# A change to a kernel

A Trainium2 kernel in Tile. Each change is traced through the code before it is run; then its result is given, and at the end why.

## The inputs

From the reference program:

~~~python
D_MODEL = 1024
BATCH = 1
SEQ = 512
DEPTH = 1
CTX_LEN = 256
GRID_W = 64
ROPE_BASE = 10000.0
NORM_EPS = 1e-6
DA_HEADS = 4
DA_QK_DIM = 64
DA_V_DIM = 2 * DA_QK_DIM
DA_WIDTH = DA_HEADS * DA_V_DIM
Q_BLOCK = 128
GLA_HEADS = 4
GLA_K_DIM = 64
GLA_V_DIM = 128
GLA_WIDTH = GLA_HEADS * GLA_V_DIM
GLA_GATE_RANK = 16
GLA_GATE_TAU = 16.0
GLA_CHUNK = 64
MIX_WIDTH = DA_WIDTH + GLA_WIDTH
IN_PROJ_SIZES = (DA_HEADS * 2 * DA_QK_DIM, DA_HEADS * 2 * DA_QK_DIM, DA_WIDTH,
                 GLA_HEADS * GLA_K_DIM, GLA_HEADS * GLA_K_DIM, GLA_WIDTH, GLA_WIDTH,
                 GLA_GATE_RANK, GLA_GATE_RANK)
IN_PROJ_DIM = sum(IN_PROJ_SIZES)
N_GROUPS = 4
EXPERTS_PER_GROUP = 8
N_EXPERTS = N_GROUPS * EXPERTS_PER_GROUP
TOP_K = 2
EXPERT_HIDDEN = 512
DISPATCH_BLOCK = 128
DEPTH_2 = 2
N_BRANCHES = 3
NA_HEADS = 8
NA_HEAD_DIM = 64
NA_WIDTH = NA_HEADS * NA_HEAD_DIM
NA_WIN_H = 8
NA_WIN_W = 16
GM_GROUPS = 4
GM_CHUNK = 128
GM_GROUP_DIM = 128
MLA_HEADS = 8
MLA_Q_RANK = 256
def setup_inputs(seed=0):
    out = dict(first_inputs(seed))
    for name, value in second_inputs(seed + 1).items():
        if name != "x":
            out[name + "_2"] = value
    return out
def setup_inputs(seed=0):
    import zlib
    import numpy as np
    out = dict(_drawn_inputs(seed))
    spreads = {}
    factors = {'norm_mix_g': 7.044,
     'norm_ffn_g': 3.747,
     'da_lambda': 8.0,
     'da_subln_g': 8.0,
     'gla_gate_b': 5.829,
     'gla_norm_g': 8.0,
     'router_group_b': 8.0,
     'router_expert_b': 7.042,
     'final_norm_g': 2.71,
     'ctx_2': 3.259,
     'g_norm1_2': 8.0,
     'g_norm2_2': 4.594,
     'na_q_gain_2': 8.0,
     'na_k_gain_2': 8.0,
     'na_rpb_2': 34.104,
     'gm_ln_g_2': 8.0,
     'gm_ln_b_2': 8.0,
     'gm_b_s_2': 8.0,
     'mla_cq_gain_2': 8.0,
     'mla_ckv_gain_2': 8.0,
     'mla_q_gain_2': 8.0,
     'mla_k_gain_2': 8.0}
    for name, (base, spread) in spreads.items():
        noise = np.random.default_rng([zlib.crc32(name.encode()), seed]).standard_normal(out[name].shape)
        drawn = base * np.exp(spread * noise) if base else spread * noise
        out[name] = jnp.asarray(drawn.astype(out[name].dtype))
    for name, factor in factors.items():
        out[name] = (out[name] * factor).astype(out[name].dtype)
    return out
~~~

## The kernel

This version passes the check below. Parts that the changes do not touch are left out, as marked.

~~~python
import math
from contextlib import ExitStack, contextmanager
import concourse.bass as bass
import concourse.tile as tile
from concourse import mybir
from concourse._compat import with_exitstack
F32 = mybir.dt.float32
F32R = mybir.dt.float32r
I32 = mybir.dt.int32
AF = mybir.ActivationFunctionType
OP = mybir.AluOpType
AX = mybir.AxisListType
P = 128
D = 1024
KD = 8
EPS = 1e-6
NE = 32
CAP = 64
LAMBDA_INIT = 0.8 - 0.6 * math.exp(-0.3 * 0)
class Heap:
    def __init__(self, tc, st, tag, n2, n3, nw):
        self.pool = st.enter_context(tc.tile_pool(name="heap" + tag, bufs=1))
        self.n2, self.n3, self.nw = n2, n3, nw
    def t2(self, name, dt=F32):
        return self.pool.tile([P, 512], dt, name=name, tag="t2", bufs=self.n2)
    def t3(self, name, dt=F32):
        return self.pool.tile([P, 768], dt, name=name, tag="t3", bufs=self.n3)
    def w8(self, name, dt=F32):
        return self.pool.tile([P, 2048], dt, name=name, tag="w8", bufs=self.nw)
    def many(self, count, n, name, dt=F32):
        per = 512 // n
        out = []
        for i in range(0, count, per):
            t = self.t2(f"{name}{i}", dt)
            out += [t[:, j * n:(j + 1) * n] for j in range(min(per, count - i))]
        return out
class Gen:
    def __init__(self, ctx, tc, A, out, parts):
        self.ctx, self.tc, self.nc, self.A, self.out, self.parts = ctx, tc, tc.nc, A, out, parts
        self.cp = ctx.enter_context(tc.tile_pool(name="consts", bufs=1))
        self.sp = ctx.enter_context(tc.tile_pool(name="smalls", bufs=1))
        self.pm = ctx.enter_context(tc.tile_pool(name="psum", bufs=1, space=bass.MemoryType.PSUM))
        self.uid = 0
    def nm(self, s):
        self.uid += 1
        return f"{s}_{self.uid}"
    def mm(self, name="mm"):
        return self.pm.tile([P, 512], F32, name=self.nm(name), tag="mm", bufs=4)
    def dd(self, name="dd"):
        return self.pm.tile([P, 1024], F32, name=self.nm(name), tag="dd", bufs=2)
    def small(self, n, name="s", dt=F32, bufs=6):
        return self.sp.tile([P, n], dt, name=self.nm(name), tag=f"{name}{n}", bufs=bufs)
    def const(self, name, shape=None, dt=F32):
        src = self.A[name]
        t = self.cp.tile(list(src.shape) if shape is None else shape, dt, name=name + "_sb")
        self.nc.sync.dma_start(t, src)
        return t
    def copy_act(self, out, in_, scale=1.0):
        self.nc.scalar.activation(out, in_, AF.Copy, scale=scale)
    def split(self, hi, lo, src):
        self.nc.scalar.activation(hi, src, AF.Copy)
        self.nc.vector.tensor_tensor(lo, src, hi.bitcast(F32), op=OP.subtract)
    def load_split(self, src, name="w"):
        raw = self.H.w8(self.nm(name + "r"))
        self.nc.sync.dma_start(raw, src)
        hi, lo = self.H.w8(self.nm(name + "h"), F32R), self.H.w8(self.nm(name + "l"), F32R)
        self.split(hi, lo, raw)
        return hi, lo
    def mm3(self, out, pairs):
        mm, n = self.nc.tensor.matmul, len(pairs)
        for i, ((ah, al), (bh, bl)) in enumerate(pairs):
            mm(out, ah, bh, start=i == 0, stop=False)
            mm(out, ah, bl, start=False, stop=False)
            mm(out, al, bh, start=False, stop=i == n - 1)
    def rsqrt(self, out, ss, inv_n, tmp):
        nc = self.nc
        v, y, t = tmp
        nc.vector.tensor_scalar(v, ss, inv_n, EPS, op0=OP.mult, op1=OP.add)
        nc.scalar.activation(y, v, AF.Ln)
        nc.scalar.activation(y, y, AF.Exp, scale=-0.5)
        nc.vector.tensor_tensor(t, y, y, op=OP.mult)
        nc.vector.scalar_tensor_tensor(t, t, -0.5, v, op0=OP.mult, op1=OP.mult)
        nc.vector.scalar_tensor_tensor(out, t, 1.5, y, op0=OP.add, op1=OP.mult)
    def rsqrt_s(self, ss, cols, inv_n):
        r = self.small(cols, "rs")
        self.rsqrt(r, ss, inv_n, [self.small(cols, "rst") for _ in range(3)])
        return r
    def sumsq(self, tiles, n):
        nc = self.nc
        ps = self.mm("ss")
        for i, x in enumerate(tiles):
            sq = self.H.t2(self.nm("sq"))[:, :n]
            if i % 2:
                nc.vector.tensor_tensor(sq, x, x, op=OP.mult)
            else:
                nc.scalar.activation(sq, x, AF.Square)
            nc.tensor.matmul(ps[:, :n], self.ones, sq, start=i == 0, stop=i == len(tiles) - 1)
        return ps[:, :n]
    def rms_bcast(self, tiles, n, inv_n):
        ss = self.sumsq(tiles, n)
        r = self.H.t2(self.nm("r"))[:, :n]
        self.rsqrt(r, ss, inv_n, [self.H.t2(self.nm("rt"))[:, :n] for _ in range(3)])
        return r
    def norm_mod(self, xs, a, b, n, name, parts=True):
        nc = self.nc
        r = self.rms_bcast(xs, n, 1.0 / D)
        if parts:
            hi, lo = self.H.many(KD, n, name + "h", F32R), self.H.many(KD, n, name + "l", F32R)
        else:
            full = self.H.many(KD, n, name)
        for k in range(KD):
            t = self.H.t2(self.nm("nt"))[:, :n]
            nc.vector.tensor_tensor(t, xs[k], r, op=OP.mult)
            h = self.H.t2(self.nm("nh"))[:, :n] if parts else full[k]
            nc.scalar.activation(h, t, AF.Identity, bias=b[:, k:k + 1], scale=a[:, k:k + 1])
            if parts:
                self.split(hi[k], lo[k], h)
        return (hi, lo) if parts else full
    def load_x(self, src, n, name):
        xs = self.H.many(KD, n, name)
        for k in range(KD):
            self.nc.sync.dma_start(xs[k], src[k])
        return xs
    def mods(self, cc, w, b, n_groups=3, name="mod"):
# ... lines 125 to 131 left out
        s = self.cp.tile([P, KD, 32], F32, name=name + "s")
# ... lines 133 to 135 left out
        bt = self.cp.tile([P, 48], F32, name=name + "b")
        nc.sync.dma_start(bt, b)
        mod = self.cp.tile([P, 48, 2], F32, name=name)
        for g in range(n_groups):
# ... lines 140 to 149 left out
            for q in range(4):
                nc.tensor.transpose(pt[:, q * P:(q + 1) * P], sb[:, q * P:(q + 1) * P], self.ident)
            nc.vector.tensor_tensor(
                mod[:, g * 16:(g + 1) * 16, :].rearrange("p (j q) c -> p j q c", j=4),
                pt.rearrange("p (q j x) -> p j q x", q=4, j=4)[:, :, :, 0:2],
                bt[:, g * 16:(g + 1) * 16].rearrange("p (j q) -> p j q", j=4)[:, :, :, None].to_broadcast([P, 4, 4, 2]),
                op=OP.add)
        return mod
    def gain1(self, g, mod, sc, c, name):
        t = self.cp.tile([P, KD], F32, name=name)
        self.nc.vector.scalar_tensor_tensor(t, mod[:, sc * 8:sc * 8 + 8, c], 1.0, g, op0=OP.add, op1=OP.mult)
        return t
    def col(self, mod, i, c, name):
        t = self.cp.tile([P, KD], F32, name=name)
        self.nc.vector.tensor_copy(t, mod[:, i * 8:i * 8 + 8, c])
        return t
    def rows(self, ps, h, tok, w, n=256, off=0):
        wk = [(w[0][:, k * 256 + off:k * 256 + off + n], w[1][:, k * 256 + off:k * 256 + off + n]) for k in range(KD)]
        self.mm3(ps, [((tok(h[0][k]), tok(h[1][k])), wk[k]) for k in range(KD)])
    def colsT(self, ps, w, m, h, nk=KD, width=256):
        ws = [tuple(x[:, k * width + m * P:k * width + m * P + P] for x in w) for k in range(nk)]
        self.mm3(ps, [(ws[k], (h[0][k], h[1][k])) for k in range(nk)])
    def tr(self, out, in_):
        k = in_.shape[0]
        self.nc.tensor.transpose(out, in_, self.ident[:k, :k])
    def run(self):
        nc, tc = self.nc, self.tc
        self.ident = self.const("c_ident")
        self.ones = self.cp.tile([P, P], F32, name="ones")
        nc.vector.memset(self.ones, 1.0)
        dram = self.ctx.enter_context(tc.tile_pool(name="dram", bufs=1, space=bass.MemoryType.DRAM))
        self.xs_dram = [dram.tile([KD, P, 512], F32, name=f"xres{i}") for i in range(3)]
        self.ctx_dram = [dict(kna=dram.tile([2, 4, P, 256], F32, name=f"kna{i}"), vna=dram.tile([2, P, 512], F32, name=f"vna{i}"),
                              kml=dram.tile([2, 8, 96, 256], F32, name=f"kml{i}"), vml=dram.tile([2, P, 512], F32, name=f"vml{i}"))
                         for i in range(2)]
        self.v_dram = [dram.tile([512, 512], F32, name=f"vloc{i}") for i in range(2)]
        self.xctx_dram = dram.tile([KD, P, 256], F32, name="xctx")
        self.Xd = dram.tile([NE * CAP, D], F32, name="Xd")
        self.Yd = dram.tile([NE * CAP, D], F32, name="Yd")
        if "1" in self.parts:
            with ExitStack() as st:
                self.cp = st.enter_context(tc.tile_pool(name="consts_a", bufs=1))
                self.H = Heap(tc, st, "a", 52, 8, 6)
                self.front()
                self.moe()
        else:
            self.H = None
            self.xs_dram[0] = self.A["t_x"]
        with ExitStack() as st:
            self.cp = st.enter_context(tc.tile_pool(name="consts_c", bufs=1))
            self.H = Heap(tc, st, "c", 50, 9, 7)
            if "2" in self.parts:
                self.second()
            else:
                xs = self.load_x(self.xs_dram[0], 512, "xo")
                for k in range(KD):
                    nc.sync.dma_start(self.out[k], xs[k])
    def front(self):
        nc, A, H = self.nc, self.A, self.H
        nc = self.nc
        g1 = self.const("norm_mix_g")
        mod = self.mods(A["cc"], A["w_ada"], A["b_ada"], name="mod0")
        self.mod0 = mod
# ... lines 213 to 216 left out
        hc = self.norm_mod(self.load_x(A["ctxT"], 256, "cx"), a_c, b_c, 256, "hc")
        h = self.norm_mod(self.load_x(A["xT"], 512, "xx"), a_l, b_l, 512, "h")
        tok = lambda t: (lambda x: x[:, t * P:(t + 1) * P])
        W = A["w_in"]
        Mf, Mb, Msf, Msb = (self.const(n) for n in ("c_Mf", "c_Mb", "c_Msf", "c_Msb"))
        mkf, mkb = self.const("c_mkf", dt=I32), self.const("c_mkb", dt=I32)
        gg, sg = self.const("gla_norm_g"), self.const("da_subln_g")
        nc.vector.tensor_scalar(sg, sg, 1.0 - LAMBDA_INIT, None, op0=OP.mult)
        GK = H.many(6, 256, "gk")
        GV = [H.t2(f"gv{i}") for i in range(6)]
        src = [(h, t) for t in range(4)] + [(hc, t) for t in range(2)]
        w = self.load_split(W[0])
        for i, (hh, t) in enumerate(src):
            ps = self.mm()
            self.rows(ps[:, :256], hh, tok(t), w)
            self.copy_act(GK[i], ps[:, :256])
        for c in range(2):
            w = self.load_split(W[1 + c])
            for i, (hh, t) in enumerate(src):
                ps = self.mm()
                self.rows(ps[:, :256], hh, tok(t), w)
                nc.vector.tensor_copy(GV[i][:, c * 256:(c + 1) * 256], ps[:, :256])
        wl = self.cp.tile([P, KD * 32], F32, name="wlr")
        nc.sync.dma_start(wl, A["w_lr"])
        wlh, wll = self.cp.tile([P, KD * 32], F32R, name="wlrh"), self.cp.tile([P, KD * 32], F32R, name="wlrl")
        self.split(wlh, wll, wl)
        w2 = self.const("gla_w2")
        G = [H.t2(f"g{i}") for i in range(6)]
        for hh, n, base in ((h, 512, 0), (hc, 256, 4)):
# ... lines 246 to 269 left out
        S = {0: None, 1: None}
# ... lines 271 to 293 left out
        def decay(d, i):
            ps = self.mm("el")
            M = (Mf, Mb)[d]
            for t in range(2):
                nc.tensor.matmul(ps[:, t * 2:t * 2 + 2], G[i][:, d * 256 + t * P:d * 256 + (t + 1) * P], M[:, 128:130], start=True, stop=True)
            e = self.small(4, "el", bufs=16)
            nc.scalar.activation(e, ps[:, :4], AF.Exp)
            El[d, i] = e.rearrange("p (t c) -> p t c", c=2)[:, :, 0]
            return e
# ... lines 303 to 320 left out
        for i in range(4):
            po = self.dd("go")
            qd, sc = [], []
            for d in range(2):
                ps = self.mm("gb")
                M = (Mf, Mb)[d]
# ... lines 327 to 384 left out
        nlam = self.cp.tile([P, 1], F32, name="nlam")
        nc.vector.tensor_tensor(nlam, le[:, 1:2], le[:, 0:1], op=OP.subtract)
        nc.vector.tensor_scalar(nlam, nlam, -LAMBDA_INIT, None, op0=OP.add)
        V = [H.t2(f"dv{i}") for i in range(6)]
# ... lines 389 to 394 left out
        for hd in range(4):
# ... lines 396 to 414 left out
            for t in range(4):
                Pm, sums = [], []
                for m in range(2):
                    sl = slice(m * 64, m * 64 + 64)
                    s = self.dd("S")
                    for j in range(2):
                        q = (qh[sl, t * P:(t + 1) * P], ql[sl, t * P:(t + 1) * P])
                        self.mm3(s[:, j * 512:j * 512 + 384], [(q, (kh[sl, j * 384:(j + 1) * 384], kl[sl, j * 384:(j + 1) * 384]))])
                    p, sm = self.softmax(s.rearrange("p (j x) -> p j x", j=2)[:, :, :384], 768)
                    Pm.append(p)
                    sums.append(sm)
                r = self.small(2, "dr")
                nc.vector.reciprocal(r[:, 0:1], sums[0])
                nc.vector.reciprocal(r[:, 1:2], sums[1])
                nc.vector.tensor_tensor(r[:, 1:2], r[:, 1:2], nlam, op=OP.mult)
                nc.gpsimd.tensor_scalar(Pm[1], Pm[1], r[:, 1:2], None, op0=OP.mult)
                nc.vector.scalar_tensor_tensor(Pm[0], Pm[0], r[:, 0:1], Pm[1], op0=OP.mult, op1=OP.add)
                pt = self.transpose_p(Pm[0], 6)
                for kt in range(6):
                    nc.tensor.matmul(po[:, t * P:(t + 1) * P], V[kt][:, hd * P:(hd + 1) * P], pt[:, kt * P:(kt + 1) * P],
                                     start=kt == 0, stop=kt == 5)
            o = mix[hd] = H.t2(self.nm("mix"))
            self.copy_act(o, po)
            r = self.rms_bcast([o], 512, 1.0 / 128)
            nc.vector.scalar_tensor_tensor(o, o, sg[:, 0:1], r, op0=OP.mult, op1=OP.mult)
        mh, ml = H.many(8, 512, "mxh", F32R), H.many(8, 512, "mxl", F32R)
        for k in range(8):
            self.split(mh[k], ml[k], mix[k])
        X = self.load_x(A["xT"], 512, "xr")
        for c in range(4):
            w = self.load_split(A["w_out"][c])
            for m in range(2):
                ps = self.mm()
                self.colsT(ps, w, m, (mh, ml))
                i = 2 * c + m
                nc.vector.scalar_tensor_tensor(X[i], ps, self.gt1[:, i:i + 1], X[i], op0=OP.mult, op1=OP.add)
        self.X = X
    def silu(self, out, ps):
        nc = self.nc
        e = self.H.t2(self.nm("se"))
        nc.scalar.activation(e, ps, AF.Exp, scale=-1.0)
        nc.vector.tensor_scalar(e, e, 1.0, None, op0=OP.add)
        nc.vector.reciprocal(e, e)
        nc.vector.tensor_tensor(out, ps, e, op=OP.mult)
    def softmax(self, s, n):
        nc = self.nc
        m = self.small(1, "mx", bufs=24)
        nc.vector.tensor_reduce(m, s, axis=AX.XY if len(s.shape) == 3 else AX.X, op=OP.max, negate=True)
        p = (self.H.t3 if n > 512 else self.H.t2)(self.nm("p"))[:, :n]
        sm = self.small(1, "sm", bufs=24)
        po = p.rearrange("p (j x) -> p j x", j=s.shape[1]) if len(s.shape) == 3 else p
        nc.scalar.activation(po, s, AF.Exp, bias=m, accum_out=sm)
        return p, sm
    def transpose_p(self, p, nt):
# ... lines 469 to 471 left out
        for i, a in enumerate(range(0, nt, half)):
            ps = self.mm("tp")
            for j in range(half):
                self.tr(ps[:, j * P:(j + 1) * P], p[:, (a + j) * P:(a + j + 1) * P])
            if i % 2 == 0:
                self.copy_act(pt[:, a * P:(a + half) * P], ps[:, :half * P])
            else:
                nc.vector.tensor_copy(pt[:, a * P:(a + half) * P], ps[:, :half * P])
        return pt
    def moe(self):
        nc, A, H, tc = self.nc, self.A, self.H, self.tc
        g2 = self.const("norm_ffn_g")
        a2, b2 = self.gain1(g2, self.mod0, 4, 0, "a2l"), self.col(self.mod0, 3, 0, "b2l")
        X = self.X
        zt = H.w8("zeros")
        nc.gpsimd.memset(zt, 0.0)
        zeros = []
        for i in range(8):
            zeros.append(nc.gpsimd.dma_start(self.Xd[i * 256:(i + 1) * 256, :].rearrange("(p r) d -> p (r d)", p=P), zt))
        h2 = self.norm_mod(X, a2, b2, 512, "h2", parts=False)
        wr = self.const("w_router")
        br = self.const("b_router", [P, 36])
        lg = self.cp.tile([P, 4, 36], F32, name="lg")
        ps = self.mm("lg")
        for t in range(4):
            for k in range(KD):
                nc.tensor.matmul(ps[:, t * 36:(t + 1) * 36], h2[k][:, t * P:(t + 1) * P], wr[:, k, :], start=k == 0, stop=k == KD - 1)
        nc.vector.tensor_tensor(lg, ps[:, :144].rearrange("p (t c) -> p t c", t=4), br[:, None, :].to_broadcast([P, 4, 36]), op=OP.add)
        rows = [H.w8(self.nm("h2r")) for _ in range(2)]
        for t in range(4):
            for q in range(2):
                ps = self.mm("h2t")
                for j in range(4):
                    self.tr(ps[:, j * P:(j + 1) * P], h2[q * 4 + j][:, t * P:(t + 1) * P])
                o = (t % 2) * 1024 + q * 512
                if q:
                    nc.vector.tensor_copy(rows[t // 2][:, o:o + 512], ps)
                else:
                    self.copy_act(rows[t // 2][:, o:o + 512], ps)
        io8 = self.const("c_rev8")
        io4 = self.const("c_rev4")
        io32 = self.const("c_io32")
        tri = self.const("c_tri")
        ct = lambda shape, name: self.cp.tile([P] + shape, F32, name=name)
        tt, ts = nc.vector.tensor_tensor, nc.vector.tensor_scalar
        b3 = lambda ap, n: ap[:, :, None].to_broadcast([P, 4, n])
        def argmax(val, n, rev, name):
            mx, ix, oh = ct([4], name + "m"), ct([4], name + "i"), ct([4, n], name + "o")
            nc.vector.tensor_reduce(mx, val, axis=AX.X, op=OP.max)
            tt(oh, val, b3(mx, n), op=OP.is_ge)
            tt(oh, oh, rev[:, None, :].to_broadcast([P, 4, n]), op=OP.mult)
            nc.vector.tensor_reduce(ix, oh, axis=AX.X, op=OP.max)
            tt(oh, rev[:, None, :].to_broadcast([P, 4, n]), b3(ix, n), op=OP.is_equal)
            ts(ix, ix, -1.0, float(n), op0=OP.mult, op1=OP.add)
            return mx, ix, oh
        gm, gi, go = argmax(lg[:, :, 0:4], 4, io4, "ga")
        gx = ct([4, 4], "gx")
        tt(gx, lg[:, :, 0:4], b3(gm, 4), op=OP.subtract)
        nc.scalar.activation(gx, gx, AF.Exp)
        gw = ct([4], "gw")
        nc.vector.tensor_reduce(gw, gx, axis=AX.X, op=OP.add)
        nc.vector.reciprocal(gw, gw)
        eg, et = ct([4, 8], "eg"), ct([4, 8], "et")
        for g in range(4):
            o = eg if g == 0 else et
            tt(o, lg[:, :, 4 + 8 * g:12 + 8 * g], go[:, :, g:g + 1].to_broadcast([P, 4, 8]), op=OP.mult)
            if g:
                tt(eg, eg, et, op=OP.add)
        m1, i1, o1 = argmax(eg, 8, io8, "e1")
        e2 = ct([4, 8], "e2")
        nc.vector.scalar_tensor_tensor(e2, o1, -3.0e38, eg, op0=OP.mult, op1=OP.add)
        m2, i2, _ = argmax(e2, 8, io8, "e2")
        wt = ct([2, 4], "wt")
        tt(wt[:, 1], m2, m1, op=OP.subtract)
        nc.scalar.activation(wt[:, 1], wt[:, 1], AF.Exp)
        ts(wt[:, 0], wt[:, 1], 1.0, None, op0=OP.add)
        nc.vector.reciprocal(wt[:, 0], wt[:, 0])
        tt(wt[:, 0], wt[:, 0], gw, op=OP.mult)
        tt(wt[:, 1], wt[:, 1], wt[:, 0], op=OP.mult)
        eid = ct([2, 4], "eid")
        for j, i in enumerate((i1, i2)):
            nc.vector.scalar_tensor_tensor(eid[:, j], gi, 8.0, i, op0=OP.mult, op1=OP.add)
        oh = ct([2, 4, 32], "oh")
        for j in range(2):
            tt(oh[:, j], io32[:, None, :].to_broadcast([P, 4, 32]), b3(eid[:, j], 32), op=OP.is_equal)
        ob = ct([4, 32], "ob")
        tt(ob, oh[:, 0], oh[:, 1], op=OP.add)
        ps = self.mm("rk")
        for t in range(4):
            for u in range(t + 1):
                nc.tensor.matmul(ps[:, t * 32:(t + 1) * 32], tri if u == t else self.ones, ob[:, u, :], start=u == 0, stop=u == t)
        rank = ct([2, 4], "rank")
        for j in range(2):
            tt(oh[:, j], oh[:, j], ps[:, :128].rearrange("p (t e) -> p t e", t=4), op=OP.mult)
        nc.vector.tensor_reduce(rank, oh, axis=AX.X, op=OP.add)
        slot = ct([2, 4], "slot")
        nc.vector.scalar_tensor_tensor(slot, eid, float(CAP), rank, op0=OP.mult, op1=OP.add)
        idx = [[self.cp.tile([P, 1], I32, name=f"idx{j}{t}") for t in range(4)] for j in range(2)]
        for j in range(2):
            for t in range(4):
                nc.vector.tensor_copy(idx[j][t], slot[:, j, t:t + 1])
        sc = []
        for t in range(4):
            for j in range(2):
                s = nc.gpsimd.indirect_dma_start(
                    out=self.Xd[:, :], out_offset=bass.IndirectOffsetOnAxis(ap=idx[j][t][:, :1], axis=0),
                    in_=rows[t // 2][:, (t % 2) * 1024:(t % 2 + 1) * 1024], in_offset=None)
                for o in sc:
                    tc.declare_no_dep(s.ins, o.ins, reason="distinct rows")
                sc.append(s)
        x4 = lambda name: H.w8(self.nm(name))
        ys = []
        for pr in range(NE // 2):
            wg = [[None] * 2, [None] * 2]
            wu = [[None] * 2, [None] * 2]
            wd = [[None] * 2, [None] * 2]
            xb = H.w8(self.nm("xb"))
            nc.gpsimd.dma_start(xb[:, :1024], self.Xd[pr * P:(pr + 1) * P, :])
            xT = xb[:, 1024:]
            for q in range(2):
                ps = self.mm("xt")
                for j in range(4):
                    self.tr(ps[:, j * P:(j + 1) * P], xb[:, (q * 4 + j) * P:(q * 4 + j + 1) * P])
                if q:
                    nc.vector.tensor_copy(xT[:, q * 512:(q + 1) * 512], ps)
                else:
                    self.copy_act(xT[:, q * 512:(q + 1) * 512], ps)
            acc = []
            for nm, src in (("wg", A["expert_w_gate"]), ("wu", A["expert_w_up"])):
                ps = self.mm(nm)
                for half in range(2):
                    w = []
                    for e in range(2):
                        t = H.w8(self.nm(nm))
                        nc.sync.dma_start(t, src[2 * pr + e, half])
                        w.append(t)
                    for kk in range(4):
                        k = half * 4 + kk
                        for e in range(2):
                            nc.tensor.matmul(ps[64 * e:64 * e + 64, :], xT[:, k * P + 64 * e:k * P + 64 * e + 64],
                                             w[e][:, kk * 512:(kk + 1) * 512], start=k == 0, stop=k == KD - 1)
                acc.append(ps)
            hr = H.t2(self.nm("hr"))
            self.silu(hr, acc[0])
            nc.vector.tensor_tensor(hr, hr, acc[1], op=OP.mult)
            ps = self.mm("ht")
            for j in range(4):
                self.tr(ps[:, j * P:(j + 1) * P], hr[:, j * P:(j + 1) * P])
            hT = H.t2(self.nm("hT"))
            self.copy_act(hT, ps)
            py = [self.mm("py") for _ in range(2)]
            for half in range(2):
                w = []
                for e in range(2):
                    t = H.w8(self.nm("wd"))
                    nc.sync.dma_start(t, A["expert_w_down"][2 * pr + e, half])
                    w.append(t)
                for ff in range(2):
                    f = half * 2 + ff
                    for c in range(2):
                        for e in range(2):
                            nc.tensor.matmul(py[c][64 * e:64 * e + 64, :], hT[:, f * P + 64 * e:f * P + 64 * e + 64],
                                             w[e][:, ff * 1024 + c * 512:ff * 1024 + (c + 1) * 512], start=f == 0, stop=f == 3)
            yb = H.w8(self.nm("yb"))
            self.copy_act(yb[:, :512], py[0])
            nc.vector.tensor_copy(yb[:, 512:1024], py[1])
            ys.append(nc.gpsimd.dma_start(self.Yd[pr * P:(pr + 1) * P, :], yb[:, :1024]))
        yr = []
        for t in range(4):
            ab = H.w8(self.nm("ab"))
            for j in range(2):
                nc.gpsimd.indirect_dma_start(
                    out=ab[:, j * 1024:(j + 1) * 1024], out_offset=None, in_=self.Yd[:, :],
                    in_offset=bass.IndirectOffsetOnAxis(ap=idx[j][t][:, :1], axis=0))
            nc.scalar.activation(ab[:, 1024:], ab[:, 1024:], AF.Copy, scale=wt[:, 1, t:t + 1])
            nc.vector.scalar_tensor_tensor(ab[:, :1024], ab[:, :1024], wt[:, 0, t:t + 1], ab[:, 1024:], op0=OP.mult, op1=OP.add)
            yr.append(ab)
        for m in range(KD):
            ps = self.mm("yT")
            for t in range(4):
                self.tr(ps[:, t * P:(t + 1) * P], yr[t][:, m * P:(m + 1) * P])
            nc.vector.scalar_tensor_tensor(X[m], ps, self.gt2[:, m:m + 1], X[m], op0=OP.mult, op1=OP.add)
        gf = self.const("final_norm_g")
        r = self.rms_bcast(X, 512, 1.0 / D)
        for m in range(KD):
            nc.vector.scalar_tensor_tensor(X[m], X[m], gf[:, m:m + 1], r, op0=OP.mult, op1=OP.mult)
            nc.gpsimd.dma_start(self.xs_dram[0][m], X[m])
    def second(self):
        nc, A = self.nc, self.A
        self.rope_c, self.rope_s = self.const("c_rc"), self.const("c_rs")
        mods, gn1, gn2 = [], [], []
        for L in range(2):
            gn1.append(self.const(f"g_norm1_{L}"))
            gn2.append(self.const(f"g_norm2_{L}"))
            mods.append(self.mods(A["cc2"], A["w_mod"][L], A["b_mod"][L], name=f"mod2{L}"))
        for L in range(2):
            mod = mods[L]
            for c, n in ((1, 256), (0, 512)):
                last = L == 1
                kv_only = last and c == 1
                pre = f"{L}{c}"
                m = dict(a1=self.gain1(gn1[L], mod, 1, c, "a1" + pre), b1=self.col(mod, 0, c, "b1" + pre))
                if not kv_only:
                    m.update(g1=self.col(mod, 2, c, "g1" + pre), a2=self.gain1(gn2[L], mod, 4, c, "a2" + pre),
                             b2=self.col(mod, 3, c, "b2" + pre), g2=self.col(mod, 5, c, "g2" + pre))
                if c:
                    src = A["ctx2T"] if L == 0 else self.xctx_dram
                    dst = self.xctx_dram if L == 0 else None
                else:
                    src = self.xs_dram[L]
                    dst = self.out if last else self.xs_dram[1]
                self.path(L, n, m, src, dst, kv_only)
    def path(self, L, n, m, src, dst, kv_only):
        nc, A, H = self.nc, self.A, self.H
        T = n // P
        lat = n == 512
        W = A["w_in2"][L]
        sfx = f"_{L}"
        xs = self.load_x(src, n, "x2")
        h = self.norm_mod(xs, m["a1"], m["b1"], n, "h")
        del xs
        tok = lambda t: (lambda x: x[:, t * P:(t + 1) * P])
        nkeys = 768 if lat else 256
        kh = [H.t3(self.nm("nkh"), F32R) for _ in range(4)] if lat else H.many(4, 256, "nkh", F32R)
        kl = [H.t3(self.nm("nkl"), F32R) for _ in range(4)] if lat else H.many(4, 256, "nkl", F32R)
        self.qk_rows(h, T, W, 0, A["na_k_gain"][L], 1.0, [t[:, :n] for t in kh], [t[:, :n] for t in kl], "k")
        V = [H.t2(self.nm("nv")) for _ in range(T)]
# ... lines 699 to 768 left out
        gkv = self.cp.tile([P, 1], F32, name=self.nm("gkv"))
# ... lines 770 to 790 left out
        ps = self.mm()
# ... lines 792 to 796 left out
        if not kv_only:
            gcq = self.cp.tile([P, 2], F32, name=self.nm("gcq"))
# ... lines 799 to 810 left out
        gk96 = self.cp.tile([P, 96], F32, name=self.nm("gk96"))
        nc.sync.dma_start(gk96, A["mla_k_gain"][L])
        gq96 = self.cp.tile([P, 96], F32, name=self.nm("gq96"))
        nc.sync.dma_start(gq96, A["mla_q_gain"][L])
        kc = [self.cp.tile([P, 1], F32, name=self.nm("kc")) for _ in range(2)]
# ... lines 816 to 818 left out
        for half in range(2):
            wkv = self.load_split_part(A["mla_w_ukv"][L, half], 512)
            KR, VR = [H.t2(self.nm("mkr")) for _ in range(T)], H.many(T, 256, "mvr")
# ... lines 822 to 829 left out
            KR = [x[:, :384] for x in KR]
# ... lines 831 to 839 left out
            if not kv_only:
                wq = self.load_split_part(A["mla_w_uq"][L, half], 768)
                QR = [H.t2(self.nm("mqr")) for _ in range(T)]
# ... lines 843 to 906 left out
        ws = H.t2(self.nm("ws"))
# ... lines 908 to 944 left out
        acc = H.many(8, n, "acc")
# ... lines 946 to 970 left out
        X = self.load_x(src, n, "xr")
# ... lines 972 to 997 left out
        for k in range(KD):
            nc.gpsimd.dma_start(dst[k], X[k])
    def load_split_part(self, src, n):
        raw = self.H.w8(self.nm("pr"))[:, :n]
        self.nc.sync.dma_start(raw, src)
        hi, lo = self.H.w8(self.nm("ph"), F32R)[:, :n], self.H.w8(self.nm("pl"), F32R)[:, :n]
        self.split(hi, lo, raw)
        return hi, lo
    def split_gain(self, hi, lo, ps, g):
        self.nc.scalar.activation(hi, ps, AF.Copy, scale=g)
        self.nc.vector.scalar_tensor_tensor(lo, ps, g, hi.bitcast(F32), op0=OP.mult, op1=OP.subtract)
    def normalize(self, p, sm):
        r = self.small(1, "rn", bufs=24)
        self.nc.vector.reciprocal(r, sm)
        self.nc.vector.tensor_scalar(p, p, r, None, op0=OP.mult)
    def qk_rows(self, h, T, W, c0, gain, mul, hi, lo, name, blocks=False):
        nc, H = self.nc, self.H
        g = self.cp.tile([P, 1], F32, name=self.nm("g" + name))
# ... lines 1016 to 1046 left out
        nc, H = self.nc, self.H
# ... lines 1048 to 1053 left out
        tt = nc.vector.tensor_tensor
# ... lines 1055 to 1073 left out
@with_exitstack
def kernel_body(ctx: ExitStack, tc: tile.TileContext, A, out, parts="12"):
    Gen(ctx, tc, A, out, parts).run()
def layout(inp):
    import numpy as np
    f = np.float32
    A = {}
    ca = np.ascontiguousarray
    x = {k: np.asarray(v) for k, v in inp.items()}
    def tiles(v):
        return ca(v.reshape(-1, P).T)
    def chunks(w, cols):
        k, n = w.shape
        return ca(w.reshape(k // P, P, n // cols, cols).transpose(2, 1, 0, 3).reshape(n // cols, P, -1))
    def xT(v):
        return ca(v.T.reshape(KD, P, -1))
    def modw(w):
        return ca(w.reshape(KD, P, 3, 2048).transpose(2, 0, 1, 3))
# ... lines 1092 to 1096 left out
        A[n] = tiles(x[n][0])
# ... lines 1098 to 1114 left out
        A[n] = ca(x[n][0].reshape(NE, 2, 4, P, 512).transpose(0, 1, 3, 2, 4).reshape(NE, 2, P, 2048))
# ... lines 1116 to 1120 left out
    ws = []
# ... lines 1122 to 1127 left out
    for n in ("na_q_gain", "na_k_gain"):
        A[n] = ca(np.tile(x[n + "_2"], (1, 2))[:, :, None])
# ... lines 1130 to 1142 left out
        A[n] = np.stack([chunks(x[n + "_2"][i], 512) for i in range(2)])
# ... lines 1144 to 1149 left out
    for n in ("mla_q", "mla_k"):
        gn = x[n + "_gain_2"]
        A[n + "_gain"] = ca(np.broadcast_to(gn[:, None], (2, P, 96)))
        col = np.ones((2, P, 1), f)
        col[:, :64, 0] = gn[:, :64]
        A[n + "_gcol"] = col
# ... lines 1156 to 1160 left out
    A["ffn_w2"] = np.stack([np.stack([chunks(x["ffn_w2_2"][i][q * 1024:(q + 1) * 1024], 256) for q in range(4)]) for i in range(2)])
    A["c_ident"] = np.eye(P, dtype=f)
    i, j = np.arange(P)[None, :], np.arange(P)[:, None]
    one16 = f(1.0 / 16)
    mf = ((j <= i) * 1.0 - (j <= 63)) / 16
# ... lines 1166 to 1169 left out
    A["c_mkf"], A["c_mkb"] = (j <= i).astype(np.int32), (j >= i).astype(np.int32)
    tk = np.arange(512)
    pos = np.stack([tk // 64, tk % 64], -1).astype(f)
    def table(nf):
        inv = np.power(f(10000.0), -np.arange(nf, dtype=f) / f(nf)).astype(f)
        ang = (pos[:, :, None] * inv).astype(f)
        return np.cos(ang).astype(f), np.sin(ang).astype(f)
    cs, sn = table(16)
    dd = np.arange(64)
    ax, fr = dd // 32, dd % 16
    cosT, sinT = cs[:, ax, fr].T, sn[:, ax, fr].T
    cosT, sinT = np.tile(cosT, (2, 1)), np.tile(sinT, (2, 1))
    A["c_cosk"], A["c_sink"], A["c_cosq"], A["c_sinq"] = ca(cosT), ca(sinT), ca(cosT * f(0.125)), ca(sinT * f(0.125))
    rot = np.zeros((P, P), f)
    for m in range(P):
        if m % 32 < 16:
            rot[m + 16, m] = -1
        else:
            rot[m - 16, m] = 1
    A["c_rot"] = rot
    cs, sn = table(8)
    A["c_rc"], A["c_rs"] = (ca(v.reshape(4, P, 16).transpose(1, 0, 2)) for v in (cs, sn))
    rep = lambda v: ca(np.broadcast_to(np.asarray(v, f)[None], (P, len(v))))
    A["c_rev8"], A["c_rev4"], A["c_io32"] = rep(8 - np.arange(8)), rep(4 - np.arange(4)), rep(np.arange(32))
    A["c_tri"] = (j < i).astype(f)
    return A
def kernel(**inputs):
    import numpy as _np
    import concourse.bacc as _bacc
    import concourse.tile as _tile
    from concourse.bass_utils import run_bass_kernel_spmd as _run
    nc = _bacc.Bacc("TRN2", target_bir_lowering=False, num_devices=1)
    arrays, args = {}, {}
    for name, a in layout(inputs).items():
        arrays[f"in_{name}_dram"] = a
        args[name] = nc.dram_tensor(f"in_{name}_dram", a.shape, mybir.dt.from_np(a.dtype), kind="ExternalInput").ap()
    out = nc.dram_tensor("out_0_dram", (KD, P, 512), F32, kind="ExternalOutput").ap()
    with _tile.TileContext(nc) as tc:
        kernel_body(tc, args, out)
    r = _run(nc, [arrays], core_ids=[0])
    got = r.results[0]["out_0_dram"]
    return _np.ascontiguousarray(got.reshape(D, 512).T)[None]
~~~

## The check

Each version is built for the chip and then run in the instruction-level simulator with its race detector on. The run must end, and the outputs must be finite and agree with the reference within bounds. A version can fail by a data race, a semaphore race, a deadlock, NaN or inf, wrong values, a read of memory that it has not written, or a refusal by the build. The simulator fills memory that was never written with NaN and refuses most reads of bytes that still belong to an earlier tile. Tile gives a tile its slot at its first write; tiles of one tag take their slots in the order in which the code first writes them, while other ready work may be reordered; a deadlock over slots is found when the kernel is built.

## Change 1, to the kernel above

~~~diff
--- before.py
+++ after.py
@@ -16,6 +16,8 @@
 EPS = 1e-6
 NE = 32
 CAP = 64
+OVF = -(-(1024 - CAP) // CAP)
+MAXB = -(-(512 - CAP) // CAP)
 LAMBDA_INIT = 0.8 - 0.6 * math.exp(-0.3 * 0)
 class Heap:
     def __init__(self, tc, st, tag, n2, n3, nw):
@@ -38,7 +40,6 @@
     def __init__(self, ctx, tc, A, out, parts):
         self.ctx, self.tc, self.nc, self.A, self.out, self.parts = ctx, tc, tc.nc, A, out, parts
         self.cp = ctx.enter_context(tc.tile_pool(name="consts", bufs=1))
-        self.sp = ctx.enter_context(tc.tile_pool(name="smalls", bufs=1))
         self.pm = ctx.enter_context(tc.tile_pool(name="psum", bufs=1, space=bass.MemoryType.PSUM))
         self.uid = 0
     def nm(self, s):
@@ -185,11 +186,13 @@
         self.v_dram = [dram.tile([512, 512], F32, name=f"vloc{i}") for i in range(2)]
         self.xctx_dram = dram.tile([KD, P, 256], F32, name="xctx")
         self.Xd = dram.tile([NE * CAP, D], F32, name="Xd")
-        self.Yd = dram.tile([NE * CAP, D], F32, name="Yd")
+        self.Xo = dram.tile([OVF * CAP, D], F32, name="Xo")
+        self.Yd = dram.tile([(NE + OVF) * CAP, D], F32, name="Yd")
         if "1" in self.parts:
             with ExitStack() as st:
                 self.cp = st.enter_context(tc.tile_pool(name="consts_a", bufs=1))
-                self.H = Heap(tc, st, "a", 52, 8, 6)
+                self.sp = st.enter_context(tc.tile_pool(name="smalls_a", bufs=1))
+                self.H = Heap(tc, st, "a", 52, 6, 7)
                 self.front()
                 self.moe()
         else:
@@ -197,6 +200,7 @@
             self.xs_dram[0] = self.A["t_x"]
         with ExitStack() as st:
             self.cp = st.enter_context(tc.tile_pool(name="consts_c", bufs=1))
+            self.sp = st.enter_context(tc.tile_pool(name="smalls_c", bufs=1))
             self.H = Heap(tc, st, "c", 50, 9, 7)
             if "2" in self.parts:
                 self.second()
@@ -449,9 +453,9 @@
                 i = 2 * c + m
                 nc.vector.scalar_tensor_tensor(X[i], ps, self.gt1[:, i:i + 1], X[i], op0=OP.mult, op1=OP.add)
         self.X = X
-    def silu(self, out, ps):
+    def silu(self, out, ps, rows=P):
         nc = self.nc
-        e = self.H.t2(self.nm("se"))
+        e = self.H.t2(self.nm("se"))[:rows]
         nc.scalar.activation(e, ps, AF.Exp, scale=-1.0)
         nc.vector.tensor_scalar(e, e, 1.0, None, op0=OP.add)
         nc.vector.reciprocal(e, e)
@@ -485,9 +489,10 @@
         X = self.X
         zt = H.w8("zeros")
         nc.gpsimd.memset(zt, 0.0)
-        zeros = []
-        for i in range(8):
-            zeros.append(nc.gpsimd.dma_start(self.Xd[i * 256:(i + 1) * 256, :].rearrange("(p r) d -> p (r d)", p=P), zt))
+        for i in range(NE * CAP // 256):
+            nc.gpsimd.dma_start(self.Xd[i * 256:(i + 1) * 256, :].rearrange("(p r) d -> p (r d)", p=P), zt)
+        for i in range(0, OVF * CAP, 192):
+            nc.gpsimd.dma_start(self.Yd[NE * CAP + i:NE * CAP + i + 192, :].rearrange("(p r) d -> p (r d)", p=96), zt[:96])
         h2 = self.norm_mod(X, a2, b2, 512, "h2", parts=False)
         wr = self.const("w_router")
         br = self.const("b_router", [P, 36])
@@ -560,31 +565,58 @@
         for t in range(4):
             for u in range(t + 1):
                 nc.tensor.matmul(ps[:, t * 32:(t + 1) * 32], tri if u == t else self.ones, ob[:, u, :], start=u == 0, stop=u == t)
-        rank = ct([2, 4], "rank")
+        cnt, end, nb = ct([32], "cnt"), ct([32], "end"), ct([32], "nb")
+        for t in range(4):
+            nc.tensor.matmul(ps[:, 128:160], self.ones, ob[:, t, :], start=t == 0, stop=t == 3)
+        nc.vector.tensor_copy(cnt, ps[:, 128:160])
+        rank, base, sl, over = ct([2, 4], "rank"), ct([2, 4], "base"), ct([2, 4], "sl"), ct([2, 4], "over")
+        ts(nb, cnt, float(CAP), None, op0=OP.is_gt)
+        for j in range(2, MAXB + 1):
+            nc.vector.scalar_tensor_tensor(nb, cnt, float(CAP * j), nb, op0=OP.is_gt, op1=OP.add)
+        nc.vector.tensor_copy(end, nb)
+        for sh in (1, 2, 4, 8, 16):
+            nx = ct([32], f"end{sh}")
+            nc.vector.tensor_copy(nx[:, :sh], end[:, :sh])
+            tt(nx[:, sh:], end[:, sh:], end[:, :32 - sh], op=OP.add)
+            end = nx
+        n_over = self.cp.tile([P, 1], I32, name="n_over")
+        nc.vector.tensor_copy(n_over, end[:, 31:32])
+        beg = ct([32], "beg")
+        tt(beg, end, nb, op=OP.subtract)
+        ohb = ct([2, 4, 32], "ohb")
         for j in range(2):
+            tt(ohb[:, j], oh[:, j], beg[:, None, :].to_broadcast([P, 4, 32]), op=OP.mult)
             tt(oh[:, j], oh[:, j], ps[:, :128].rearrange("p (t e) -> p t e", t=4), op=OP.mult)
         nc.vector.tensor_reduce(rank, oh, axis=AX.X, op=OP.add)
-        slot = ct([2, 4], "slot")
-        nc.vector.scalar_tensor_tensor(slot, eid, float(CAP), rank, op0=OP.mult, op1=OP.add)
+        nc.vector.tensor_reduce(base, ohb, axis=AX.X, op=OP.add)
+        ts(over, rank, float(CAP), None, op0=OP.is_ge)
+        nc.vector.scalar_tensor_tensor(sl, eid, float(CAP), rank, op0=OP.mult, op1=OP.add)
+        nc.vector.scalar_tensor_tensor(base, base, float(CAP), rank, op0=OP.mult, op1=OP.add)
+        ts(base, base, float((NE - 1) * CAP), None, op0=OP.add)
+        tt(base, base, sl, op=OP.subtract)
+        tt(base, base, over, op=OP.mult)
+        tt(sl, sl, base, op=OP.add)
         idx = [[self.cp.tile([P, 1], I32, name=f"idx{j}{t}") for t in range(4)] for j in range(2)]
         for j in range(2):
             for t in range(4):
-                nc.vector.tensor_copy(idx[j][t], slot[:, j, t:t + 1])
-        sc = []
-        for t in range(4):
-            for j in range(2):
-                s = nc.gpsimd.indirect_dma_start(
-                    out=self.Xd[:, :], out_offset=bass.IndirectOffsetOnAxis(ap=idx[j][t][:, :1], axis=0),
-                    in_=rows[t // 2][:, (t % 2) * 1024:(t % 2 + 1) * 1024], in_offset=None)
-                for o in sc:
-                    tc.declare_no_dep(s.ins, o.ins, reason="distinct rows")
-                sc.append(s)
-        x4 = lambda name: H.w8(self.nm(name))
-        ys = []
+                nc.vector.tensor_copy(idx[j][t], sl[:, j, t:t + 1])
+        def scatter(dst, index, last):
+            sc = []
+            for t in range(4):
+                for j in range(2):
+                    s = nc.gpsimd.indirect_dma_start(
+                        out=dst[:, :], out_offset=bass.IndirectOffsetOnAxis(ap=index[j][t][:, :1], axis=0),
+                        in_=rows[t // 2][:, (t % 2) * 1024:(t % 2 + 1) * 1024], in_offset=None, bounds_check=last, oob_is_err=False)
+                    for o in sc:
+                        tc.declare_no_dep(s.ins, o.ins, reason="distinct rows")
+                    sc.append(s)
+        scatter(self.Xd, idx, NE * CAP - 1)
+        nov = nc.values_load(n_over[0:1, 0:1], min_val=0, max_val=OVF)
+        cur = self.cp.tile([P, 1], F32, name="cur")
+        pcol = self.const("c_pcol")
+        with tc.If(nov > 0):
+            self.further_blocks(nov, sl, end, cur, pcol, scatter)
         for pr in range(NE // 2):
-            wg = [[None] * 2, [None] * 2]
-            wu = [[None] * 2, [None] * 2]
-            wd = [[None] * 2, [None] * 2]
             xb = H.w8(self.nm("xb"))
             nc.gpsimd.dma_start(xb[:, :1024], self.Xd[pr * P:(pr + 1) * P, :])
             xT = xb[:, 1024:]
@@ -635,7 +667,7 @@
             yb = H.w8(self.nm("yb"))
             self.copy_act(yb[:, :512], py[0])
             nc.vector.tensor_copy(yb[:, 512:1024], py[1])
-            ys.append(nc.gpsimd.dma_start(self.Yd[pr * P:(pr + 1) * P, :], yb[:, :1024]))
+            nc.gpsimd.dma_start(self.Yd[pr * P:(pr + 1) * P, :], yb[:, :1024])
         yr = []
         for t in range(4):
             ab = H.w8(self.nm("ab"))
@@ -656,6 +688,79 @@
         for m in range(KD):
             nc.vector.scalar_tensor_tensor(X[m], X[m], gf[:, m:m + 1], r, op0=OP.mult, op1=OP.mult)
             nc.gpsimd.dma_start(self.xs_dram[0][m], X[m])
+    def further_blocks(self, nov, sl, end, cur, pcol, scatter):
+        nc, A, H, tc = self.nc, self.A, self.H, self.tc
+        ts = nc.vector.tensor_scalar
+        z = H.w8("zo")
+        nc.gpsimd.memset(z, 0.0)
+        for i in range(0, OVF * CAP, 192):
+            nc.gpsimd.dma_start(self.Xo[i:i + 192, :].rearrange("(p r) d -> p (r d)", p=96), z[:96])
+        far = self.cp.tile([P, 2, 4], F32, name="far")
+        ts(far, sl, float(NE * CAP), 4096.0, op0=OP.is_lt, op1=OP.mult)
+        nc.vector.scalar_tensor_tensor(far, sl, -float(NE * CAP), far, op0=OP.add, op1=OP.add)
+        ido = [[self.cp.tile([P, 1], I32, name=f"ido{j}{t}") for t in range(4)] for j in range(2)]
+        for j in range(2):
+            for t in range(4):
+                ts(far[:, j, t:t + 1], far[:, j, t:t + 1], 0.0, None, op0=OP.max)
+                nc.vector.tensor_copy(ido[j][t], far[:, j, t:t + 1])
+        scatter(self.Xo, ido, OVF * CAP - 1)
+        nc.vector.memset(cur, 0.0)
+        f = self.cp.tile([P, 36], F32, name="ovf")
+        iw = [self.cp.tile([P, 1], I32, name=f"ovw{h}") for h in range(2)]
+        ix, iy = self.cp.tile([P, 1], I32, name="ovx"), self.cp.tile([P, 1], I32, name="ovy")
+        xb, ws = H.w8("oxb"), [H.w8(f"ow{h}") for h in range(2)]
+        hr, hT = H.t2("ohr"), H.t2("ohT")
+        with tc.For_i(0, nov, 1):
+            ts(f[:, :32], end, cur[:, 0:1], None, op0=OP.is_le)
+            nc.vector.tensor_reduce(f[:, 32:33], f[:, :32], axis=AX.X, op=OP.add)
+            for h in range(2):
+                ts(f[:, 33:34], f[:, 32:33], 2.0 * P, float(h * P), op0=OP.mult, op1=OP.add)
+                nc.vector.tensor_tensor(iw[h], f[:, 33:34], pcol, op=OP.add)
+            nc.vector.scalar_tensor_tensor(f[:, 34:35], cur, float(CAP), pcol, op0=OP.mult, op1=OP.add)
+            nc.vector.tensor_copy(ix, f[:, 34:35])
+            ts(f[:, 35:36], f[:, 34:35], float(NE * CAP), None, op0=OP.add)
+            nc.vector.tensor_copy(iy, f[:, 35:36])
+            ts(cur, cur, 1.0, None, op0=OP.add)
+            def fetch(out, src, index, n=P):
+                nc.gpsimd.indirect_dma_start(out=out, out_offset=None, in_=src,
+                                             in_offset=bass.IndirectOffsetOnAxis(ap=index[:n, :1], axis=0))
+            fetch(xb[:CAP, :1024], self.Xo[:, :], ix, CAP)
+            xT = xb[:, 1024:]
+            ps = self.mm("oxt")
+            for k in range(KD):
+                self.tr(ps[:, k * CAP:(k + 1) * CAP], xb[:CAP, k * P:(k + 1) * P])
+            self.copy_act(xT[:, :512], ps)
+            acc = []
+            for nm in ("gate", "up"):
+                ps = self.mm("oa")
+                for h in range(2):
+                    w = ws[h]
+                    fetch(w, A["expert_w_" + nm].rearrange("e h p f -> (e h p) f"), iw[h])
+                    for kk in range(4):
+                        k = 4 * h + kk
+                        nc.tensor.matmul(ps[:CAP], xT[:, k * CAP:(k + 1) * CAP], w[:, kk * 512:(kk + 1) * 512],
+                                         start=k == 0, stop=k == KD - 1)
+                acc.append(ps)
+            self.silu(hr[:CAP], acc[0][:CAP], rows=CAP)
+            nc.vector.tensor_tensor(hr[:CAP], hr[:CAP], acc[1][:CAP], op=OP.mult)
+            ps = self.mm("oht")
+            for j in range(4):
+                self.tr(ps[:, j * CAP:(j + 1) * CAP], hr[:CAP, j * P:(j + 1) * P])
+            self.copy_act(hT[:, :256], ps[:, :256])
+            py = [self.mm("opy") for _ in range(2)]
+            for h in range(2):
+                w = ws[h]
+                fetch(w, A["expert_w_down"].rearrange("e h p f -> (e h p) f"), iw[h])
+                for ff in range(2):
+                    k = 2 * h + ff
+                    for c in range(2):
+                        nc.tensor.matmul(py[c][:CAP], hT[:, k * CAP:(k + 1) * CAP], w[:, ff * 1024 + c * 512:ff * 1024 + (c + 1) * 512],
+                                         start=k == 0, stop=k == 3)
+            yb = xb
+            for c in range(2):
+                nc.vector.tensor_copy(yb[:CAP, c * 512:(c + 1) * 512], py[c][:CAP])
+            nc.gpsimd.indirect_dma_start(out=self.Yd[:, :], out_offset=bass.IndirectOffsetOnAxis(ap=iy[:CAP, :1], axis=0),
+                                         in_=yb[:CAP, :1024], in_offset=None)
     def second(self):
         nc, A = self.nc, self.A
         self.rope_c, self.rope_s = self.const("c_rc"), self.const("c_rs")
@@ -1191,6 +1296,7 @@
     A["c_rc"], A["c_rs"] = (ca(v.reshape(4, P, 16).transpose(1, 0, 2)) for v in (cs, sn))
     rep = lambda v: ca(np.broadcast_to(np.asarray(v, f)[None], (P, len(v))))
     A["c_rev8"], A["c_rev4"], A["c_io32"] = rep(8 - np.arange(8)), rep(4 - np.arange(4)), rep(np.arange(32))
+    A["c_pcol"] = np.arange(P, dtype=f)[:, None].copy()
     A["c_tri"] = (j < i).astype(f)
     return A
 def kernel(**inputs):
~~~

### Trace

1. Hunks in order.
- `OVF = -(-960//64) = 15`, `MAXB = -(-448//64) = 7`.
- The pool `smalls` leaves `__init__` and becomes `smalls_a` and `smalls_c`, one per phase.
- New DRAM tile `Xo` [960, 1024]; `Yd` grows to [47·64 = 3008, 1024]. Heap "a" goes from t2/t3/w8 = 52/8/6 to 52/6/7.
- `silu` gains `rows`.
- `moe`: `zt` also zeroes `Yd` rows 2048 to 3007.
- `moe`: counts go to `ps[:, 128:160]`; new constants `cnt, end, nb, base, sl, over, end1..16, n_over, beg, ohb, cur, c_pcol`; `scatter` gains `bounds_check`; `values_load` and `tc.If(nov > 0)` are added.
- The unused lists `wg, wu, wd, ys` go.
- `further_blocks`: tag w8 `zo, oxb, ow0, ow1`; tag t2 `ohr, ohT, se`; tag mm five kinds; a `For_i`.
- `layout` adds `c_pcol`.

2. SBUF space, phase a. Before: 52·2 + 8·3 + 6·8 = 176 KiB. After: 104 + 18 + 56 = 178 KiB. New constants: `ohb` 1 KiB, nine [32] tiles 1152 B, `f` 144 B and about 25 narrow tiles, roughly 3 KiB. `smalls_a` now holds only phase-a tags, which gives a little back. Phase c already carries 100 + 27 + 56 = 183 KiB of heap. The lines that allocate part of `consts_a` are left out, so the total cannot be formed; growth is about 5 KiB.

3. Does t3 with 6 slots block `front`? Printed users: `Pm[0]` and `Pm[1]` from `softmax`, both live until the combine. The allocations in `transpose_p` and of `kh`/`kl` are left out. If those are t3 as well, the peak is 2 + 2 + 1 = 5, within 6. The printed lines show no cycle.

4. w8 slots at the `If`. `zt` is released after its DMAs. `rows[0]` and `rows[1]` stay live into the block, since `scatter(self.Xo, ...)` reads them. Inside come `zo`, `oxb`, `ow0`, `ow1`: 2 + 4 = 6 of 7, or 7 with `zt` still counted. The pair loop's `xb` is written later in code, so it takes its slot after these.

5. PSUM tag mm, 4 slots, one loop trip. `oxt` is freed by `copy_act(xT[:, :512], ps)`. Two `oa` tiles live until `silu` and the product, `oht` is third, and `opy` ×2 follow once `oa` is read. The `rk` tile is last read by `tt(oh[:, j], ...)` before the block. Peak 3 at one time, so no wait is circular.

6. Counts in the `rk` bank. TensorE issues the four rank groups, then the count group with `start=t == 0`. The Trainium skill, "PSUM — Partial Sum Buffer", states that a first matmul clears the written-bits of the whole bank on its quadrants but not the data, and that two groups open at once would break. Here every rank group has ended before the count group starts, and matmuls complete in program order. Columns 0:128 keep their values, and columns 128:160 are written by four matmuls before `tensor_copy(cnt, ...)`.

7. Block arithmetic. `nb` = number of j in 1..7 with `cnt > 64j`: cnt 64 gives 0, 65 gives 1, 512 gives 7. The prefix sum writes a fresh `nx` at each shift; `nx[:, :sh]` and `nx[:, sh:]` cover all 32 columns. The total is at most 960/64 = 15, matching `max_val=OVF`. `cnt`, `nb` and the first `end` are each written before being read.

8. Slots. For rank ≥ 64, `sl` = beg·64 + rank + 1984 = 2048 + beg·64 + (rank − 64). First overflow token: row 2048. Largest: below 2048 + 15·64 = 3008, the height of `Yd`. For rank < 64, `over` = 0 and `sl` = eid·64 + rank as before. `ohb` reads `oh` before the next VectorE line overwrites it, in code order on one tile. In `scatter(self.Xd, idx, 2047)` overflow rows exceed the bound and are dropped; the kept rows are distinct, which supports `declare_no_dep`.

9. Zero fills. `range(0, 960, 192)` gives 0, 192, …, 768; each piece is 96 partitions × 2 rows = 2048 elements, equal to `zt[:96]`. The last `Yd` piece ends at 2048 + 960 = 3008. `Xo` is covered 0 to 959 by `z` before its scatter. So the final gather over `self.Yd[:, :]` finds all rows written whether or not the block runs. No `declare_no_dep` touches the zero DMAs, so their write-after-write order against later scatters stays tracked.

10. Does the block run? With 1024 assignments over 32 experts the mean is 32. The passing kernel has no overflow path and agrees with the reference, so on these inputs either no expert exceeds 64 or the effect is within bounds. `nov` = 0 is likely, leaving the block to be built but skipped.

11. The block if taken. `far` = sl − 2048 + 4096 for normal tokens: 2048 to 4095, above 959 and dropped; overflow tokens map to 0..959. Trip 0: `cur` = 0, the expert is the count of `end ≤ 0`, the first with a block; `iw[h]` = 256e + 128h + p, at most 8191 of 8192 rows; `ix` = p, 64 used. Last trip 14: `ix` up to 959, `iy` up to 3007. `cur` is memset before its first read; `pcol` is loaded outside.

12. Shapes and engines. `tr(ps[:, k*64:(k+1)*64], xb[:64, k*128:...])` gives [128, 64] with `ident[:64, :64]`; 8 × 64 = 512 columns, all written before the copy. `oht` writes and reads 256 columns. Matmuls write `ps[:64]`, and only `[:CAP]` is read. `silu` and the product each take one PSUM input. GpSimd touches SBUF and DRAM only. `yb = xb` overwrites columns 0:1024 after the transposes read them; `xT` lies at 1024:1536.

13. Refetch of `ws[h]` three times per trip: each fetch follows matmul reads of the same tile, a dependency that Tile tracks, and the loop's back edge is a full barrier. The `tensor_tensor` into int32 `iw[h]` computes in fp32 on values below 2^24. On `values_load`, on a `For_i` nested in an `If`, and on tiles first written inside one, the Trainium skill does not say.

14. Weighing. No certain fault appears in the printed lines. Possible ones, by order met: a refusal over space or the new control flow, then a slot deadlock on t3 in lines left out. The riskiest new access is the final gather over the enlarged `Yd`, closed by the loop `for i in range(0, OVF * CAP, 192)` that zeroes rows 2048 to 3007 outside the `If`. The forecast is a pass, with moderate confidence.

Verdict before the run: it passes the check (chance of passing: 60 in 100).

### Result

The version passed the check.

## Why change 1 passed

A near version deadlocked:

~~~text
DeadlockException: Deadlock detected!
Tile oxb_643_4185 (needed by I-4157, BassTileLoopBlock from kernel.py::707) is waiting for a slot of tag 'w8' of pool 'heapa' (bufs=6); only 2 of that tag's slots are held (by h2r_632_3859, h2r_633_3860), but this control-flow block can't start until as many are free as its body uses.
If the tiles on a line above must be live at the same time, raise bufs= for their tag or give some of them another tag.
  line 1313, in kernel: with _tile.TileContext(nc) as tc:
~~~

From that version to this one (the hunks that bear on the fault; 3 others are left out):

~~~diff
--- before.py
+++ after.py
@@ -193,5 +192,6 @@
             with ExitStack() as st:
                 self.cp = st.enter_context(tc.tile_pool(name="consts_a", bufs=1))
-                self.H = Heap(tc, st, "a", 52, 8, 6)
+                self.sp = st.enter_context(tc.tile_pool(name="smalls_a", bufs=1))
+                self.H = Heap(tc, st, "a", 52, 6, 7)
                 self.front()
                 self.moe()
@@ -705,8 +706,10 @@
         scatter(self.Xo, ido, OVF * CAP - 1)
         nc.vector.memset(cur, 0.0)
+        f = self.cp.tile([P, 36], F32, name="ovf")
+        iw = [self.cp.tile([P, 1], I32, name=f"ovw{h}") for h in range(2)]
+        ix, iy = self.cp.tile([P, 1], I32, name="ovx"), self.cp.tile([P, 1], I32, name="ovy")
+        xb, ws = H.w8("oxb"), [H.w8(f"ow{h}") for h in range(2)]
+        hr, hT = H.t2("ohr"), H.t2("ohT")
         with tc.For_i(0, nov, 1):
-            f = self.cp.tile([P, 36], F32, name="ovf")
-            iw = [self.cp.tile([P, 1], I32, name=f"ovw{h}") for h in range(2)]
-            ix, iy = self.cp.tile([P, 1], I32, name="ovx"), self.cp.tile([P, 1], I32, name="ovy")
             ts(f[:, :32], end, cur[:, 0:1], None, op0=OP.is_le)
             nc.vector.tensor_reduce(f[:, 32:33], f[:, :32], axis=AX.X, op=OP.add)
@@ -722,5 +725,4 @@
                 nc.gpsimd.indirect_dma_start(out=out, out_offset=None, in_=src,
                                              in_offset=bass.IndirectOffsetOnAxis(ap=index[:n, :1], axis=0))
-            xb = H.w8(self.nm("oxb"))
             fetch(xb[:CAP, :1024], self.Xo[:, :], ix, CAP)
             xT = xb[:, 1024:]
@@ -733,5 +735,5 @@
                 ps = self.mm("oa")
                 for h in range(2):
-                    w = H.w8(self.nm("ow"))
+                    w = ws[h]
                     fetch(w, A["expert_w_" + nm].rearrange("e h p f -> (e h p) f"), iw[h])
                     for kk in range(4):
@@ -746,9 +747,8 @@
             for j in range(4):
                 self.tr(ps[:, j * CAP:(j + 1) * CAP], hr[:CAP, j * P:(j + 1) * P])
-            hT = H.t2(self.nm("ohT"))
             self.copy_act(hT[:, :256], ps[:, :256])
             py = [self.mm("opy") for _ in range(2)]
             for h in range(2):
-                w = H.w8(self.nm("ow"))
+                w = ws[h]
                 fetch(w, A["expert_w_down"].rearrange("e h p f -> (e h p) f"), iw[h])
                 for ff in range(2):
@@ -757,5 +757,5 @@
                         nc.tensor.matmul(py[c][:CAP], hT[:, k * CAP:(k + 1) * CAP], w[:, ff * 1024 + c * 512:ff * 1024 + (c + 1) * 512],
                                          start=k == 0, stop=k == 3)
-            yb = H.w8(self.nm("oyb"))
+            yb = xb
             for c in range(2):
                 nc.vector.tensor_copy(yb[:CAP, c * 512:(c + 1) * 512], py[c][:CAP])
~~~

The place that failed in the near version is tag `w8` at `tc.For_i(0, nov, 1)`. The deciding rule comes from the message: a control-flow block cannot start until as many slots of a tag are free as its body uses.

In the near version the body made eight `w8` tiles: `oxb`, six `ow` (gate, up and down, two halves each) and `oyb`. The two `h2r` tiles, which `scatter(self.Xo, ...)` reads inside the `If`, held 2 of 6 slots. Only 4 were free, so `oxb` waited for ever. The message does not print the body's exact need, only that it exceeds 4. The need is not simply the number of tiles made: the body of this version makes six `mm` tiles on 4 slots and still passed.

This version creates `xb, ws = H.w8("oxb"), [H.w8(f"ow{h}") ...]` before the loop and reuses them through `w = ws[h]` and `yb = xb`. The body touches three `w8` tiles. `Heap(tc, st, "a", 52, 6, 7)` gives 7 slots, so 2 `h2r` + `zo` + 3 = 6 fit. Either edit alone: not run.

The passing kernel's pair loop makes 14 fresh `w8` tiles per trip on 6 slots. It is safe because it is a Python loop, unrolled, where slots recycle one by one.

No run shows whether `nov > 0`, so the block's values may be unexercised. The pass settles nothing about the chip.

The trace in hindsight. Step 4 decided it with "6 of 7", but counted live tiles without the rule for block entry. Step 14 ranked the `Yd` gather riskiest, while the near run points to `w8`.

False steps:
- Step 1, "tag mm five kinds": four names (`oxt`, `oa`, `oht`, `opy`), six tiles.
- Step 5, "Peak 3 at one time": `oht` is first written from `hr`, after the last reads of both `oa`, so the needed peak is 2.
- Step 2, "about 25 narrow tiles": the diff adds 18 besides `sl`, which replaces `slot` (`base`, `over`, `n_over`, `cur`, `c_pcol`, `far`, eight `ido`, two `iw`, `ix`, `iy`). The estimate of roughly 3 KiB still holds.

Steps 2 and 3 rested on left-out lines, and step 10 on a guess.

The pass settles space, the t3 slots, and that `values_load` and a `For_i` inside an `If` build. Whether the block of steps 11 to 13 executed stays open.

To carry over. When a change adds a `tc.For_i` whose body uses pool tiles, count per tag the slots held at entry by outside tiles that the body does not use, and compare the free remainder with what the body needs, which is not simply the number of tiles it makes. An allocation pattern that recycles slots in an unrolled Python loop can deadlock there.
